# A change to a kernel

A Trainium2 kernel in Tile. Each change is traced through the code before it is run; then its result is given, and at the end why.

## The inputs

From the reference program:

~~~python
D_MODEL = 1024
BATCH = 1
SEQ = 256
DEPTH = 2
CTX_LEN = 256
GRID_W = 64
EPS = 1e-6
N_BRANCH = 4
BRANCH_W = 512
Q_BLOCK = 128
ROPE_BASE = 10000.0
MLA_HEADS = 8
MLA_NOPE = 64
MLA_ROPE = 32
MLA_V = 64
MLA_Q_RANK = 256
MLA_KV_RANK = 128
NA_HEADS = 8
NA_HEAD_DIM = 64
NA_WIN_R = 8
NA_WIN_C = 16
HY_WIDTH = 512
HY_ORDER = 2
HY_SHORT = 3
HY_EMB = 33
HY_FFN = 64
HY_TARGET = 1e-2
HY_FAST_DECAY_PCT = 0.3
HY_SLOW_DECAY_PCT = 1.5
GLA_HEADS = 4
GLA_DK = 64
GLA_DV = 128
GLA_GATE_RANK = 16
GLA_TAU = 16.0
GLA_CHUNK = 64
IN_TOTAL = (MLA_Q_RANK + MLA_KV_RANK + MLA_ROPE + MLA_HEADS * MLA_V
            + 4 * NA_HEADS * NA_HEAD_DIM + (HY_ORDER + 2) * HY_WIDTH
            + 2 * GLA_HEADS * GLA_DK + 2 * GLA_HEADS * GLA_DV + 2 * GLA_GATE_RANK
            + N_BRANCH * D_MODEL)
Z_NAMES = ('mla_z', 'na_z', 'hy_z', 'gla_z')
kernel_name = 'hybrid_parallel_mla_na_hyena_gla'
~~~

The reference program's inputs, by name, type and shape:

~~~text
x: float32 [1, 256, 1024]
c: float32 [1, 1024]
ctx: float32 [1, 256, 1024]
c_ctx: float32 [1024]
ada_w: float32 [2, 1024, 3072]
ada_b: float32 [2, 3072]
pre_g: float32 [2, 1024]
post_g: float32 [2, 1024]
w_in: float32 [2, 1024, 10688]
mla_q_norm: float32 [2, 256]
mla_w_uq: float32 [2, 256, 768]
mla_kv_norm: float32 [2, 128]
mla_w_ukv: float32 [2, 128, 1024]
na_rpb: float32 [2, 8, 15, 31]
hy_conv_w: float32 [2, 3, 1536]
hy_conv_b: float32 [2, 1536]
hy_pe_w1: float32 [2, 33, 64]
hy_pe_b1: float32 [2, 64]
hy_pe_freq: float32 [2, 2, 64]
hy_pe_w2: float32 [2, 64, 64]
hy_pe_b2: float32 [2, 64]
hy_pe_w3: float32 [2, 64, 2048]
hy_skip: float32 [2, 2, 512]
gla_wg2: float32 [2, 2, 16, 256]
gla_bg: float32 [2, 2, 256]
gla_norm: float32 [2, 128]
w_branch: float32 [2, 4, 512, 1024]
w_out: float32 [2, 1024, 1024]
~~~

## The kernel

This version passes the check below. Parts that the changes do not touch are left out, as marked.

~~~python
import math
from contextlib import ExitStack
import numpy as np
import concourse.bass as bass
import concourse.tile as tile
from concourse import mybir
F32 = mybir.dt.float32
F32R = mybir.dt.float32r
U8 = mybir.dt.uint8
AF = mybir.ActivationFunctionType
ALU = mybir.AluOpType
AX = mybir.AxisListType
P = 128
D = 1024
KT = D // P
SEQ = 256
CTX = 256
NTOK = CTX + SEQ
DEPTH = 2
GRID_W = 64
EPS = 1e-6
CHUNK = 64
# ... lines 23 to 36 left out
    for name, at in (
        [(z, _start(z)) for z in Z_NAMES]
        + [(f"na_{c}", _start("na_qkv") + 512 * i) for i, c in enumerate("qkv")]
        + [(f"hy_{c}", _start("hy_proj") + 512 * i) for i, c in enumerate(("x1", "x2", "u"))]
        + [("gla_qk", _start("gla_qk")), ("gla_v", _start("gla_v"))]
        + [(f"merge{i}", _start("merge") + 512 * i) for i in range(8)]
# ... lines 43 to 47 left out
for _n, _c in CHUNKS.items():
    CH_OFF[_n] = _o
    _o += D * len(_c)
W_TOTAL = _o
BY_CHANNEL = Z_NAMES + ("na_q", "na_k", "hy_x1", "hy_x2", "hy_u", "gla_qk")
# ... lines 53 to 59 stand in the diff
def _constants():
    f32 = np.float32
    out = {}
    out["ident"] = np.eye(P, dtype=f32)
    k = np.arange(128)[None, :] + 0.5
    j = np.arange(128)[:, None]
# ... lines 66 to 77 left out
    win = np.exp(-t_norm[:, None] * deltas[None, :]).astype(f32)
# ... lines 79 to 85 left out
    sign = np.repeat(np.array([-1.0, 1.0, -1.0, 1.0]), 8)
    sin = np.concatenate([np.zeros((CTX, 32)), np.sin(a4) * sign]).astype(f32)
    krt = np.stack([cos, sin])
    out["kr_tab"] = np.ascontiguousarray(krt[:, CTX:].reshape(2, 2, P, 32).transpose(2, 1, 0, 3))
    sc = 96.0 ** -0.5
    ev = np.concatenate([np.ones((64, NTOK)), cos.T, sin.T]) * sc
# ... lines 92 to 100 stand in the diff
    return out
def _pieces(w, k, n):
    b, rows, cols = w.shape
    return w.reshape(b, rows // (k * P), k, P, cols // n, n).transpose(0, 4, 1, 3, 2, 5).reshape(b, -1)
def _layout(x, c, ctx, c_ctx, ada_w, ada_b, pre_g, post_g, w_in, mla_q_norm, mla_w_uq, mla_kv_norm, mla_w_ukv, na_rpb,
            hy_conv_w, hy_conv_b, hy_pe_w1, hy_pe_b1, hy_pe_freq, hy_pe_w2, hy_pe_b2, hy_pe_w3, hy_skip, gla_wg2, gla_bg,
            gla_norm, w_branch, w_out):
    L = DEPTH
    f32 = np.float32
# ... lines 110 to 117 stand in the diff
        wi.append(_pieces(w_in[:, :, cols], *((KT, P) if name in BY_CHANNEL else (4, len(cols) // 2))))
    d["w_in"] = np.concatenate(wi, axis=1)
    d["w_branch"] = _pieces(w_branch.reshape(L * 4, 512, D), 4, 256).reshape(L, 4, 4, -1)
    d["w_out"] = _pieces(w_out, 4, 256).reshape(L, 8, -1)
    par = np.zeros((L, P, NPAR), f32)
    def put(name, a):
# ... lines 124 to 129 stand in the diff
    put("conv_b", hy_conv_b.reshape(L, 12, P).transpose(0, 2, 1))
    put("bg", gla_bg.reshape(L, 4, P).transpose(0, 2, 1))
    put("gla_norm", gla_norm[:, :, None])
    put("b1", hy_pe_b1[:, :, None])
    put("f1", hy_pe_freq[:, 0, :, None])
    put("b2", np.concatenate([hy_pe_b2, hy_pe_b2], axis=1)[:, :, None])
# ... lines 136 to 159 left out
    for r in range(2):
        wg[:, 16 * r : 16 * r + 16, r] = gla_wg2[:, r].reshape(L, 16, 2, P)
    d["wg2"] = wg
    return {k: np.ascontiguousarray(v) for k, v in d.items()}
TWO_PI = 2.0 * math.pi
PI_C1 = 6.28125
PI_C2 = float(np.float32(TWO_PI - PI_C1))
# ... lines 167 to 173 stand in the diff
class Block:
    def __init__(self, ctx, tc, dram, out):
        self.tc, self.nc, self.d, self.out = tc, tc.nc, dram, out
        pool = lambda name, bufs, **kw: ctx.enter_context(tc.tile_pool(name=name, bufs=bufs, **kw))
        self.const = pool("const", 1)
# ... lines 179 to 196 stand in the diff
        self.ab = [self.small.tile([P, 2, 2, KT], F32, tag=f"ab{l}", name=f"ab{l}") for l in range(DEPTH)]
    def spawn(self, gen, prio):
        t = Task(gen, prio, self.clock)
        i = len(self.tasks)
        while i and self.tasks[i - 1].prio > prio:
            i -= 1
        self.tasks.insert(i, t)
        return t
    def drive(self):
        while self.tasks:
            go, soon = None, None
            for t in self.tasks:
# ... lines 209 to 212 left out
                if t.ready <= self.clock:
                    go = t
                    break
                soon = t.ready if soon is None else min(soon, t.ready)
            if go is None:
                assert soon is not None, "tasks wait for one another"
# ... lines 219 to 229 left out
    def name(self, base):
        self.n += 1
        return f"{base}_{self.n}"
    def S(self, base="s", shape=(P, 512)):
        return self.s.tile(list(shape), F32, tag="s", name=self.name(base))
    def T(self, base="t", shape=(P, 512)):
        return self.tp.tile(list(shape), F32, tag="t", name=self.name(base))
    def M(self, base):
        return self.mg.tile([P, 2, 512], F32, tag="mg", name=self.name(base))
# ... lines 239 to 243 left out
    def t(self, cols, base="tiny"):
        return self.tiny.tile([P, cols], F32, tag=f"t{cols}", name=self.name(base))
    def ps(self, pool, base, shape=(P, 512)):
        return pool.tile(list(shape), F32, tag="ps", name=self.name(base))
    def mul(self, eng, out, a, b):
        eng.tensor_tensor(out=out, in0=a, in1=b, op=ALU.mult)
    def add(self, eng, out, a, b):
        eng.tensor_tensor(out=out, in0=a, in1=b, op=ALU.add)
    def sub(self, eng, out, a, b):
        eng.tensor_tensor(out=out, in0=a, in1=b, op=ALU.subtract)
    def stt(self, out, a, s, b, op0, op1):
        self.nc.vector.scalar_tensor_tensor(out=out, in0=a, scalar=s, in1=b, op0=op0, op1=op1)
    def ts(self, out, a, s1, op0, s2=None, op1=None, eng=None):
        kw = {} if op1 is None else {"op1": op1}
        (eng or self.nc.vector).tensor_scalar(out=out, in0=a, scalar1=s1, scalar2=s2, op0=op0, **kw)
    def mm(self, out, lhsT, rhs, start=True, stop=True, skip=False, cost=None):
        self.nc.tensor.matmul(out, lhsT, rhs, start=start, stop=stop, skip_group_check=skip)
        if cost is None:
            cols = 1
            for w in rhs.shape[1:]:
                cols *= w
# ... lines 265 to 273 stand in the diff
    def rstd(self, ss, cols, scale=1.0):
        nc = self.nc
        m, r = self.t(cols, "ms"), self.t(cols, "rstd")
        nc.gpsimd.tensor_scalar(out=m, in0=ss, scalar1=scale, scalar2=EPS, op0=ALU.mult, op1=ALU.add)
        nc.gpsimd.tensor_tensor(out=r, in0=m, in1=self.mhalf[:, :cols], op=ALU.pow)
        return r
    def split(self, hi, lo, src, lo_eng=None):
        self.nc.scalar.copy(hi, src)
        self.sub(lo_eng or self.nc.vector, lo, src, hi.bitcast(F32))
    def piece(self, src, k, n, spare=False):
        nc = self.nc
        raw = self.raw.tile([P, 1024], F32, tag="raw", name=self.name("raw"))
        nc.sync.dma_start(raw[:, : k * n], src.rearrange("(p f) -> p f", p=P))
        if spare:
            parts = [[self.s.tile([P, 512], F32R, tag="s", name=self.name("w")) for _ in range(2)] for _ in range(2)]
        else:
            parts = [self.wp.tile([P, 1024], F32R, tag=tag, name=self.name(tag)) for tag in ("wh", "wl")]
            parts = [(t[:, : k * n // 2], t[:, k * n // 2 : k * n]) for t in parts]
        out = []
        for f in range(2):
            hi, lo = (p[f] for p in parts)
            sl = slice(f * k * n // 2, (f + 1) * k * n // 2)
            nc.scalar.copy(hi, raw[:, sl])
            self.sub(nc.vector, lo, raw[:, sl], hi.bitcast(F32))
            out += [[t[:, i * n : i * n + n] for t in (hi, lo)] for i in range(k // 2)]
        return out
# ... lines 300 to 302 left out
    def w_tok(self, l, name, c, n=256):
        return self.rows([self.w_in(l, name, 2 * c + i, 4, n) for i in range(2)])
    @staticmethod
    def rows(halves):
        return sum(halves, []).__getitem__
    def hT(self, s, kt, a, b):
        hi, lo = self.h[s]
        return hi[:, kt, a:b], lo[:, kt, a:b]
    def tok(self, w, lhs, nk, s, base):
        ps = self.ps(self.pmm, base, (P, 2, 256))
        for i in range(2):
            for kt in range(nk):
                self.mm3(ps[:, i, :], lhs(s, kt, i * P, i * P + P), w(kt), kt == 0, kt == nk - 1)
                if kt % 2:
                    yield 0
        return ps
    def proj_chan(self, l, name, ct, streams):
        w = self.w_in(l, name, ct, KT, P)
        ps = self.ps(self.pmm, "pc")
# ... lines 322 to 327 left out
    def setup(self):
        nc, d = self.nc, self.d
        C = self.const
        cc = C.tile([P, KT, 2], F32, tag="cc", name="cc")
        nc.scalar.dma_start(cc, d["cc"])
        self.par = []
        self.mhalf = C.tile([P, 4], F32, tag="mhalf", name="mhalf")
        nc.gpsimd.memset(self.mhalf, -0.5)
        self.ones = C.tile([P, P], F32, tag="ones", name="ones")
        nc.gpsimd.memset(self.ones, 1.0)
        self.sv = C.tile([P, KT, 32], F32, tag="sv", name="sv")
        nc.gpsimd.memset(self.sv, 0.0)
        th = C.tile([P, KT, 2], F32, tag="th", name="th")
        nc.scalar.activation(th, cc, AF.Tanh, scale=0.5)
        self.ts(th, th, 0.5, ALU.mult, 0.5, ALU.add)
        self.mul(nc.vector, self.sv[:, :, 0:2], th, cc)
# ... lines 344 to 350 stand in the diff
            p = C.tile([P, NPAR], F32, tag=f"par{l}", name=f"par{l}")
            nc.scalar.dma_start(p, d["par"][l])
            self.par.append(p)
        self.ident = C.tile([P, P], F32, tag="ident", name="ident")
        nc.scalar.dma_start(self.ident, d["ident"])
        self.dft = C.tile([P, 8, P], F32, tag="dft", name="dft")
    def setup_rest(self):
        nc, d = self.nc, self.d
        C = self.const
        self.kr_tab = C.tile([P, 2, 2, 32], F32, tag="kr_tab", name="kr_tab")
        nc.scalar.dma_start(self.kr_tab, d["kr_tab"])
        self.causal = C.tile([P, 2, P], U8, tag="causal", name="causal")
        c32 = self.T("c32", (P, 2, P))
# ... lines 364 to 427 stand in the diff
        for half in range(2):
            sl = slice(half * 512, half * 512 + 512)
            pg = self.T("pg")
            nc.gpsimd.dma_start(pg, d["post_g"][l : l + 1, sl].to_broadcast([P, 512]))
            for s in streams:
                g = self.S("gate")
# ... lines 434 to 437 left out
    def norm_in(self, l, s, xt, delay=4.0):
        nc = self.nc
        yield delay
        v = 1 - s
        ab = self.ab[l]
        xn = []
        for i in range(2):
            ss = self.t(1, "ss")
            a = [self.T("xn"), self.T("xn")]
            ss2 = self.t(2, "ss2")
            for j in range(2):
                nc.scalar.activation(a[j], xt[j][:, i, :], AF.Square, accum_out=ss2[:, j : j + 1])
            self.add(nc.vector, ss, ss2[:, 0:1], ss2[:, 1:2])
            r = self.rstd(ss, 1, 1.0 / D)
# ... lines 452 to 462 stand in the diff
                for i in range(2):
                    self.tr(ps[:, kk, i * P : i * P + P], xn[i][kt // 4][:, (kt % 4) * P : (kt % 4) * P + P])
            h32 = self.T("h32", (P, 2, 256))
            for kk in range(2):
                a, b = (ab[:, v, i, 2 * q + kk : 2 * q + kk + 1] for i in (1, 0))
                if kk:
                    nc.scalar.activation(h32[:, kk, :], ps[:, kk, :], AF.Identity, scale=a, bias=b)
                else:
                    self.ts(h32[:, kk, :], ps[:, kk, :], a, ALU.mult, b, ALU.add)
            self.split(hi[:, 2 * q : 2 * q + 2, :], lo[:, 2 * q : 2 * q + 2, :], h32, nc.vector if q % 2 else nc.gpsimd)
            self.h[s] = (hi, lo)
            self.hq[s] = q + 1
# ... lines 475 to 481 stand in the diff
        self.stt(r, k, -PI_C1, arg, ALU.mult, ALU.add)
        self.stt(arg, k, -PI_C2, r, ALU.mult, ALU.add)
        self.stt(r, k, -PI_C3, arg, ALU.mult, ALU.add)
        self.ts(r, r, PI_MAX, ALU.min, -PI_MAX, ALU.max)
        nc.scalar.activation(arg, r, AF.Sin)
# ... lines 487 to 494 stand in the diff
    def filter_in(self, l, n):
# ... lines 496 to 511 stand in the diff
        nc, d = self.nc, self.d
        (pos, w), win, *more = loaded or (self.filter_mlp(l), None)
        yield 4.0
        ps = self.ps(self.pa, "f1")
        self.mm(ps[:64, 0:256], w[:33, 0:64], pos[:33, 0:256])
# ... lines 517 to 519 left out
        ps = self.ps(self.pa, "f2")
        self.mm(ps[:, 0:256], w[:64, 64:192], a1[:64])
        a2 = self.sin_of(ps[:, 0:256], l, "b2", "f2")
        hl = self.small.tile([P, 256], F32R, tag="a2", name=self.name("a2"))
        nc.scalar.copy(hl, a2)
        self.sub(nc.vector, hl[64:128], a2[64:128], hl.bitcast(F32)[64:128])
        a2 = hl.rearrange("p (j e) -> p e j", e=2)
# ... lines 527 to 533 stand in the diff
                w3 = w3s[dr]
                hi, lo = self.F("w3h", F32R, "gh"), self.F("w3l", F32R, "gl")
                nc.scalar.copy(hi, w3)
                nc.gpsimd.memset(lo[64:128].bitcast(F32), 0.0)
                self.sub(nc.vector, lo[:64], w3[:64], hi.bitcast(F32)[:64])
                parts.append((hi, lo))
# ... lines 540 to 582 left out
    def zgate(self, l, name, outs, merge_tiles=False):
# ... lines 584 to 603 left out
        ps = self.ps(self.pa, "sc")
# ... lines 605 to 615 left out
        pp = self.ps(self.pt, "pt", (P, 4, P))
# ... lines 617 to 624 left out
    def attention(self, outs, qk, v, bias, ys, g, ct):
        last = None
        for s in outs:
            nk = 256 if s == 0 else 512
            units, pts = [], []
            for h in range(2):
                pt = [self.T("pt", (P, 2, 256)) for _ in range(nk // 256)]
                for i in range(2):
                    yield lambda: sum(not u.done for u in self.units) < 3
                    q, k = qk(h, s * 256 + i * P, nk)
                    u = self.spawn(self.unit(q, k, nk, bias[h][:, i, :] if s == 1 and bias is not None else None,
                                             [t[:, :, i * P : i * P + P] for t in pt]), 0)
                    self.units = [w for w in self.units if not w.done] + [u]
                    units.append(u)
                    yield 0
                pts.append(pt)
            last = self.spawn(self.values(units, pts, v, ys, g, ct, s), 0)
# ... lines 642 to 649 stand in the diff
                self.mm(py[64 * h : 64 * h + 64, 0:256], v(b, ct * P + 64 * h, ct * P + 64 * h + 64), pts[h][b // 2][:, b % 2, :],
                        b == 0, b == nb - 1, cost=0.22)
        sl = slice(s * 256, s * 256 + 256)
        self.gated(ys, ct, py[:, 0:256], g()[ct][:, sl], sl)
        yield 2.5
    def gated(self, ys, ct, src, g, sl):
        nc = self.nc
# ... lines 657 to 662 stand in the diff
        xt, kr, junk = self.T("xt"), self.T("kr"), self.T("junk")
        ss = self.t(2, "lss")
        if full:
            nc.scalar.activation(junk[:, 0:256], ps[:, 0:256], AF.Square, scale=1.0 / 16, accum_out=ss[:, 0:1])
# ... lines 667 to 681 left out
        sl = slice(tt * P, tt * P + P)
# ... lines 683 to 694 left out
    def mla(self, l, outs, g, ys):
# ... lines 696 to 702 left out
        ks = [self.S("ke"), self.S("ko")]
# ... lines 704 to 707 left out
        for tt in range(4):
# ... lines 709 to 715 left out
        for ct in range(4):
# ... lines 717 to 723 left out
            qs = []
# ... lines 725 to 761 left out
    def na(self, l, outs, qs, ks, v, g, ys):
        nc, d = self.nc, self.d
        for ct in range(4):
            bias = []
            for h in range(2):
                b = self.T("nab", (P, 2, 256))
                nc.gpsimd.dma_start(b, d["na_bias"][l, 2 * ct + h])
                bias.append(b)
            yield lambda: len(ks) > ct
            yield 1.5
            yield from self.attention(outs, lambda h, t0, nk: (qs[ct][h][:, t0 : t0 + P], ks[ct][:, 0:nk]), v, bias, ys, g, ct)
        yield lambda: all(t.done for t in self.pvs)
    def short_conv(self, l, which, ps, ct, outs, keep=False):
# ... lines 775 to 784 left out
    def hyena_in(self, l, name, which, outs, o):
        nc = self.nc
        ys = []
# ... lines 788 to 813 left out
    def hyena(self, l, outs, u, x1, g2, ys):
        nc = self.nc
        for n in range(2):
# ... lines 817 to 821 left out
            for s in outs:
# ... lines 823 to 863 left out
                else:
                    sl = slice(s * 256, s * 256 + 256)
# ... lines 866 to 893 left out
    def gla(self, l, outs, qkv, g, ys):
# ... lines 895 to 924 left out
        ss = {}
        for tt in o:
# ... lines 927 to 929 left out
        for tt in o:
# ... lines 931 to 944 left out
    def gla_dir(self, p, r, outs, la, q, k, v, o):
# ... lines 946 to 975 left out
        ps = self.ps(self.pt, "ktp", (P, 4, P))
        for tt in range(4):
# ... lines 978 to 982 left out
        for par in range(2):
            for c in order[:-1]:
                if c % 2 != par:
                    continue
                rows = slice(64 * par, 64 * par + 64)
# ... lines 988 to 994 left out
        for n, c in enumerate(order[:-1]):
            src = kv[c % 2][:, (c // 2) * P : (c // 2) * P + P]
# ... lines 997 to 1008 left out
        for s in outs:
# ... lines 1010 to 1012 left out
            for i in range(2):
                tt = 2 * s + i
                for h in range(2):
                    self.mm(ps[:, i, h, :], kt_[:, tt * P : tt * P + P], qp[h][:, tt * P : tt * P + P])
            nc.vector.copy_predicated(at.rearrange("p i h t -> p (i h) t"), self.causal[:, r, :].unsqueeze(1).to_broadcast([P, 4, P]),
                                      ps.rearrange("p i h t -> p (i h) t"))
            yield 0.5
# ... lines 1020 to 1026 stand in the diff
                    self.mm(po[:, i, h, :], at[:, i, h, :], v(tt, (2 * p + h) * P, (2 * p + h) * P + P), i == 0 and h == 0, False, skip=True)
            for i in range(2):
                tt = 2 * s + i
                for cc in range(2):
                    c = 2 * tt + cc
# ... lines 1032 to 1035 left out
            for i in range(2):
                dst = o[2 * s + i][:, 2 * p * P : 2 * p * P + 2 * P]
                src = po[:, i].rearrange("p h t -> p (h t)")
# ... lines 1039 to 1043 left out
    def merge_gates(self, l, i, c, outs):
        w = self.w_tok(l, f"merge{2 * i + c // 2}", c % 2)
        gates = {}
        for s in outs:
            ps = yield from self.tok(w, self.hT, KT, s, "pj")
# ... lines 1049 to 1069 stand in the diff
        if s not in mT:
            mT[s] = (self.hp.tile([P, KT, 256], F32R, tag=f"hh{s}", name=self.name("mh")),
                     self.hp.tile([P, KT, 256], F32R, tag=f"hl{s}", name=self.name("ml")))
        hi, lo = mT[s]
        for i in range(2):
            ps = self.ps(self.pt, "mt", (P, 4, P))
            for kk in range(4):
                self.tr(ps[:, kk, :], merged[s, half][:, i, kk * P : kk * P + P])
            hv, lv = hi[:, 4 * half : 4 * half + 4, i * P : i * P + P], lo[:, 4 * half : 4 * half + 4, i * P : i * P + P]
            nc.scalar.activation(hv, ps, AF.Copy, scale=0.25)
# ... lines 1080 to 1143 stand in the diff
        if l == 0:
            self.rest = self.spawn(self.ada_rest(), 2)
        gates = yield from self.gate_list(l, 0, (0, 1), outs)
        yield lambda: mla.done
# ... lines 1148 to 1153 left out
        for c in (2, 3):
            gates = yield from self.gate_list(l, 0, (c,), outs)
            yield from self.merge_list(l, 0, (c,), gates, ys, merged, True)
        ys = self.ytiles()
        box[0], box[1] = ys
        gz["gla"] = yield from self.zgate(l, "gla_z", outs)
        gates = yield from self.gate_list(l, 3, range(4), outs)
# ... lines 1161 to 1172 left out
        gz["na"] = yield from self.zgate(l, "na_z", outs)
        gates = yield from self.gate_list(l, 2, range(4), outs)
        yield lambda: hy.done
        yield from self.merge_list(l, 2, range(4), gates, ysh, merged, False)
        vs = yield from self.tok_values(l, "na_v")
# ... lines 1178 to 1241 stand in the diff
        self.spawn(layers(), 5)
        with self.tc.manual_schedule(engines={mybir.EngineType.PE}):
            self.drive()
# ... lines 1245 to 1258 left out
~~~

## The check

Each version is built for the chip and then run in the instruction-level simulator with its race detector on. The run must end, and the outputs must be finite and agree with the reference within bounds. A version can fail by a data race, a semaphore race, a deadlock, NaN or inf, wrong values, a read of memory that it has not written, or a refusal by the build. The simulator fills memory that was never written with NaN and refuses most reads of bytes that still belong to an earlier tile. Tile gives a tile its slot at its first write; tiles of one tag take their slots in the order in which the code first writes them, while other ready work may be reordered; a deadlock over slots is found when the kernel is built. The race detector takes semaphore waits and drains, with what follows from them, as order. Queue order serves between TensorE's matmuls and transposes, except in the row-tile case below; on another engine it does not order a compute instruction's write after an earlier compute instruction's read, whatever the distance. It also counts as data races, when nothing orders them, two engines on one PSUM bank and 32-partition quadrant, reads included; two matmuls from different row tiles of one tiling mode into one bank and quadrant; and two Pool instructions in which different Q7 cores both read or both write the same 16 partitions, the cores being counted from each operand's start partition. A wait on an engine's compute instruction covers its earlier compute instructions. Most reads of SBUF or PSUM bytes last written under another tensor's name are refused, padding included.

## Change 1, to the kernel above

~~~diff
--- before.py
+++ after.py
@@ -53,7 +53,7 @@
 PAR = {}
 _o = 0
 for _n, _w in (("pre_g", 8), ("q_norm", 2), ("kv_norm", 1), ("conv_w", 36), ("conv_b", 12), ("bg", 4), ("gla_norm", 1),
-               ("b1", 1), ("f1", 1), ("b2", 1), ("f2", 1)):
+               ("b1", 1), ("f1", 1), ("b2", 1), ("f2", 1), ("ada_b", 16), ("sel", 2)):
     PAR[_n] = (_o, _w)
     _o += _w
 NPAR = _o
@@ -92,9 +92,6 @@
     od = np.concatenate([cos.T, sin.T, np.ones((64, NTOK))]) * sc
     out["q_tab"] = np.ascontiguousarray(np.stack([ev, od], axis=1)[:, :, CTX:].astype(f32))
     out["q_ctx"] = np.ascontiguousarray(np.stack([ev, od], axis=1)[:, :, 0].astype(f32))
-    m = np.ones((P, NTOK), f32)
-    m[:, ::CHUNK] = 0
-    out["scan_mask"] = m
     a, b = np.arange(P)[:, None], np.arange(P)[None, :]
     same = a // CHUNK == b // CHUNK
     out["causal"] = np.stack([same & (a <= b), same & (a >= b)], axis=1).astype(f32)
@@ -110,8 +107,8 @@
     d = {}
     d["xin"] = np.concatenate([ctx[0], x[0]], axis=0).reshape(4, P, D)
     d["cc"] = np.stack([c[0].reshape(KT, P).T, c_ctx.reshape(KT, P).T], axis=2)
-    d["ada_w"] = ada_w
-    d["ada_b"] = np.repeat(ada_b.reshape(L, 3, 4, 256), 32, axis=2)
+    d["ada_w"] = ada_w.reshape(L, 2, 4, P, 3, 4, 256).transpose(0, 4, 5, 1, 3, 2, 6)
+    d["gate_b"] = np.stack([ada_b[:, 2 * D :]] * 2, axis=1)
     d["post_g"] = post_g
     wi = []
     for name, cols in CHUNKS.items():
@@ -124,6 +121,8 @@
         o, w = PAR[name]
         par[:, : a.shape[1], o : o + w] = a
     put("pre_g", pre_g.reshape(L, KT, P).transpose(0, 2, 1))
+    put("ada_b", ada_b[:, : 2 * D].reshape(L, 16, P).transpose(0, 2, 1))
+    put("sel", np.stack([(np.arange(P) % 32 == v)[None].repeat(L, 0) for v in range(2)], axis=2))
     put("q_norm", mla_q_norm.reshape(L, 2, P).transpose(0, 2, 1))
     put("kv_norm", mla_kv_norm.reshape(L, 1, P).transpose(0, 2, 1))
     put("conv_w", hy_conv_w.reshape(L, 3 * 12, P).transpose(0, 2, 1))
@@ -167,7 +166,7 @@
 PI_C3 = float(np.float32(TWO_PI - PI_C1 - PI_C2))
 PI_MAX = 3.1415925
 MAGIC = 12582912.0
-ADA_AT, ADA_STEP = (5.5, 30.0), 1.5
+ADA_AT = (6.0, 9.0, 18.0, 21.0, 29.0, 32.0, 35.0, 38.0)
 class Task:
     def __init__(self, gen, prio, ready):
         self.gen, self.prio, self.ready, self.cond, self.done = gen, prio, ready, None, False
@@ -179,18 +178,17 @@
         self.small = pool("small", 1)
         self.hp = pool("hp", 1)
         self.mg = pool("mg", 4)
-        self.raw = pool("raw", 2)
+        self.raw = pool("raw", 3)
         self.wp = pool("wp", 4)
         self.gt = pool("gt", 8)
         self.gy = pool("gy", 4)
         self.s = pool("s", 20)
-        self.tp = pool("tp", 14)
+        self.tp = pool("tp", 15)
         self.tiny = pool("tiny", 6)
         self.dr = pool("dr", 1, space=bass.MemoryType.DRAM)
-        self.pmm = pool("pmm", 3, space=bass.MemoryType.PSUM)
-        self.pa = pool("pa", 2, space=bass.MemoryType.PSUM)
+        self.pmm = pool("pmm", 2, space=bass.MemoryType.PSUM)
+        self.pa = pool("pa", 4, space=bass.MemoryType.PSUM)
         self.pt = pool("pt", 2, space=bass.MemoryType.PSUM)
-        self.py = pool("py", 1, space=bass.MemoryType.PSUM)
         self.n = 0
         self.clock = 0.0
         self.tasks = []
@@ -265,9 +263,9 @@
             cost = cols / 2400 if rhs.dtype == F32R else 4 * max(cols, 64) / 2400
         self.clock += cost
     def mm3(self, out, l, r, start, stop):
-        self.mm(out, l[0], r[0], start=start, stop=False)
-        self.mm(out, l[0], r[1], start=False, stop=False)
-        self.mm(out, l[1], r[0], start=False, stop=stop)
+        self.mm(out, l[0], r[0], start, False, skip=True)
+        self.mm(out, l[0], r[1], False, False, skip=True)
+        self.mm(out, l[1], r[0], False, stop, skip=True)
     def tr(self, out, in_):
         self.nc.tensor.transpose(out, in_, self.ident)
         self.clock += 0.107
@@ -344,7 +342,7 @@
         self.filt = [self.dr.tile([2, 4, P, 512], F32, tag=f"filt{l}", name=f"filt{l}") for l in range(DEPTH)]
         self.gate = [self.dr.tile([2, D], F32, tag=f"gate{l}", name=f"gate{l}") for l in range(DEPTH)]
         self.xres = self.dr.tile([4, P, D], F32, tag="xres", name="xres")
-    def ident_load(self):
+    def load_first(self):
         nc, d = self.nc, self.d
         C = self.const
         for l in range(DEPTH):
@@ -364,64 +362,69 @@
         nc.scalar.dma_start(c32, d["causal"])
         nc.gpsimd.tensor_copy(self.causal, c32)
         self.scan_mask = C.tile([P, NTOK], F32, tag="scan_mask", name="scan_mask")
-        nc.scalar.dma_start(self.scan_mask, d["scan_mask"])
+        nc.gpsimd.memset(self.scan_mask, 1.0)
+        nc.gpsimd.memset(self.scan_mask[:, ::CHUNK], 0.0)
         self.q_ctx = C.tile([P, 2], F32, tag="q_ctx", name="q_ctx")
         nc.scalar.dma_start(self.q_ctx, d["q_ctx"])
     def pp(self, l, name, i=0, rows=P):
         o, _ = PAR[name]
         return self.par[l][:rows, o + i : o + i + 1]
-    def ada_load(self, l, part, kt, first):
-        src = self.d["ada_w"][l, kt * P : (kt + 1) * P, part * D : (part + 1) * D]
-        if not first or part == 0 and kt < 2:
-            r = self.raw.tile([P, D], F32, tag="raw", name=self.name("adaw"))
-            self.nc.sync.dma_start(r, src)
-            return r[:, 0:512], r[:, 512:1024]
-        r = self.wp.tile([P, D], F32, tag=("wh", "wl")[kt % 2], name=self.name("adaw"))
-        self.nc.sync.dma_start(r, src)
-        return r[:, 0:512], r[:, 512:1024]
-    def ada(self, l, part, pieces=None):
-        nc, d = self.nc, self.d
-        rows = self.small.tile([P, 256], F32, tag=f"rows{part}", name=self.name("rows"))
-        nc.gpsimd.dma_start(rows, d["ada_b"][l, part])
-        for kt in range(KT):
-            if pieces:
-                w = pieces[kt]
-                yield max(0.0, ADA_AT[part] + ADA_STEP * kt - self.clock)
-            else:
-                w = self.ada_load(l, part, kt, False)
-                yield 7.0
-            if kt == 0 or not pieces:
-                ps = self.ps(self.pmm if pieces else self.pa, "ada")
-            for j in range(4):
-                self.mm(ps[32 * j : 32 * j + 32, 0:256], self.sv[:, kt, :], w[j // 2][:, (j % 2) * 256 : (j % 2) * 256 + 256],
-                        kt == 0 or not pieces, kt == KT - 1 or not pieces, skip=True, cost=0.16)
-            if kt == KT - 1 or not pieces:
-                self.add(nc.vector, rows, rows, ps[:, 0:256])
-            if not pieces:
-                yield 5.0
+    def ada_load(self, l, part, j, half, tile):
+        self.nc.sync.dma_start(tile, self.d["ada_w"][l, part, j, half].rearrange("p k n -> p (k n)"))
+        return tile
+    def ada_raw(self):
+        return self.raw.tile([P, 1024], F32, tag="raw", name=self.name("adaw"))
+    def ada_mm(self, half, w, ps, start, stop):
+        for g in range(4):
+            self.mm(ps[32 * g : 32 * g + 32, 0:256], self.sv[:, 4 * half + g, :], w[:, g * 256 : g * 256 + 256], start, stop, skip=True, cost=0.13)
+    def ada_sum(self, l, part, j, rows):
+        nc = self.nc
+        o, _ = PAR["sel"]
+        sel = self.par[l][:, o : o + 2]
+        ps = self.ps(self.pt, "adat")
         if part == 2:
-            for v in range(2):
-                for j in range(4):
-                    nc.gpsimd.dma_start(self.gate[l][v, j * 256 : j * 256 + 256], rows[32 * j + v : 32 * j + v + 1, :])
+            self.mm(ps[0:2, 0:256], sel, rows)
+            t = self.T("gb")
+            nc.gpsimd.dma_start(t[0:2, 0:256], self.d["gate_b"][l, :, j * 256 : j * 256 + 256])
+            self.add(nc.vector, t[0:2, 256:512], ps[0:2, 0:256], t[0:2, 0:256])
+            nc.gpsimd.dma_start(self.gate[l][:, j * 256 : j * 256 + 256], t[0:2, 256:512])
             return
-        yield 1.0
-        ps = self.ps(self.pt, "adat")
         for b in range(2):
-            self.tr(ps[:, b * P : b * P + P], rows[:, b * P : b * P + P])
-        view = ps[:, 0:256].rearrange("p (b j w) -> p j b w", b=2, j=4)
-        for v in range(2):
-            dst = self.ab[l][:, v, part, :].rearrange("p (j b) -> p j b", j=4)
-            src = view[:, :, :, v]
-            if part == 0:
-                nc.vector.tensor_copy(dst, src)
-            else:
-                o, w = PAR["pre_g"]
-                pre = self.par[l][:, o : o + w].rearrange("p (j b) -> p j b", j=4)
-                self.stt(dst, src, 1.0, pre, ALU.add, ALU.mult)
-        yield 1.0
+            self.mm(ps[:, 2 * b : 2 * b + 2], rows[:, b * P : b * P + P], sel)
+        dst = self.ab[l][:, :, part, 2 * j : 2 * j + 2]
+        cols = lambda name, i: self.par[l][:, PAR[name][0] + i : PAR[name][0] + i + 2].unsqueeze(1).to_broadcast([P, 2, 2])
+        self.add(nc.vector, dst, ps[:, 0:4].rearrange("p (b v) -> p v b", b=2), cols("ada_b", 8 * part + 2 * j))
+        if part == 1:
+            self.stt(dst, dst, 1.0, cols("pre_g", 2 * j), ALU.add, ALU.mult)
+    def ada_first(self, pieces):
+        for j in range(4):
+            for part in range(2):
+                yield max(0.0, ADA_AT[2 * j + part] - self.clock)
+                ps = self.ps(self.pa, "ada")
+                for half in range(2):
+                    self.ada_mm(half, pieces[j, part, half], ps, half == 0, half == 1)
+                rows = self.T("rows")
+                self.nc.vector.tensor_copy(rows[:, 0:256], ps[:, 0:256])
+                yield 0.8
+                self.ada_sum(0, part, j, rows[:, 0:256])
+            self.abq[0] = j + 1
     def ada_rest(self):
         for l, part in ((0, 2), (1, 0), (1, 1), (1, 2)):
-            yield from self.ada(l, part)
+            for j in range(4):
+                rows = self.small.tile([P, 256], F32, tag="rows", name=self.name("rows"))
+                for half in range(2):
+                    w = self.ada_load(l, part, j, half, self.ada_raw())
+                    yield 7.0
+                    ps = self.ps(self.pa, "ada")
+                    self.ada_mm(half, w, ps, True, True)
+                    if half:
+                        self.add(self.nc.vector, rows, rows, ps[:, 0:256])
+                    else:
+                        self.nc.vector.tensor_copy(rows, ps[:, 0:256])
+                    yield 5.0
+                self.ada_sum(l, part, j, rows)
+            if l == 1 and part == 1:
+                self.abq[1] = 4
     def gates(self, l, streams):
         nc, d = self.nc, self.d
         out = {s: [] for s in streams}
@@ -452,11 +455,13 @@
             for j in range(2):
                 self.ts(a[j], xt[j][:, i, :], r, ALU.mult)
             xn.append(a)
-        yield lambda: self.ab_done[l]
         hi = self.hp.tile([P, KT, 256], F32R, tag=f"hh{s}", name=self.name("hh"))
         lo = self.hp.tile([P, KT, 256], F32R, tag=f"hl{s}", name=self.name("hl"))
         yield 5.0
         for q in range(4):
+            if self.abq[l] <= q:
+                yield lambda: self.abq[l] > q
+                yield 0.8
             ps = self.ps(self.pt, "ht", (P, 2, 256))
             for kk in range(2):
                 kt = 2 * q + kk
@@ -475,7 +480,8 @@
             yield 1.0
     def sin_of(self, ps, l, bn, fn):
         nc = self.nc
-        arg, k, r = (t[:, 0:256] for t in (self.S("arg"), self.S("argk"), self.S("argr")))
+        t, u = self.T("arg"), self.T("argr")
+        arg, k, r = t[:, 0:256], t[:, 256:512], u[:, 0:256]
         self.ts(arg, ps, self.pp(l, bn), ALU.add, self.pp(l, fn), ALU.mult)
         self.ts(k, arg, 1.0 / TWO_PI, ALU.mult, MAGIC, ALU.add)
         self.ts(k, k, MAGIC, ALU.subtract)
@@ -487,8 +493,9 @@
         return arg
     def filter_mlp(self, l):
         nc, d = self.nc, self.d
-        pos, w = self.S("pos"), self.S("w12")
-        nc.scalar.dma_start(pos[:33, 0:256], d["pos"])
+        t = self.T("pos")
+        pos, w = t[:, 0:256], t[:, 256:448]
+        nc.scalar.dma_start(pos[:33], d["pos"])
         nc.scalar.dma_start(w[:33, 0:64], d["w1"][l])
         nc.scalar.dma_start(w[:64, 64:192], d["w2"][l])
         return pos, w
@@ -496,16 +503,16 @@
         nc, d = self.nc, self.d
         w3 = []
         for dr in range(2):
-            w3.append(self.S("w3"))
+            w3.append((self.T if l else self.S)("w3"))
             col = (n * 2 + dr) * 512
             nc.sync.dma_start(w3[dr], d["w3"][l, :, col : col + 512])
-        skip = self.S("skip")
+        skip = (self.T if l else self.S)("skip")
         nc.scalar.dma_start(skip, d["skip"][l, n : n + 1, :].to_broadcast([P, 512]))
         return skip, w3
-    def window(self):
+    def window(self, alloc):
         win = []
         for e in range(2):
-            win.append(self.S("win"))
+            win.append(alloc("win"))
             self.nc.sync.dma_start(win[e], self.d["window"][e])
         return win
     def filters(self, l, loaded=None):
@@ -527,7 +534,7 @@
         yield 6.0
         for n in range(2):
             f, ab = {}, {}
-            win = win or self.window()
+            win = win or self.window(self.T)
             skip, w3s = more[n] if more else self.filter_in(l, n)
             parts = []
             for dr in range(2):
@@ -642,8 +649,8 @@
             self.pvs.append(last)
         return last
     def values(self, units, pts, v, ys, g, ct, s):
-        yield lambda: all(u.done for u in units)
-        py = self.ps(self.py, "y")
+        yield lambda: all(u.done for u in units) and g() and self.filt_task.done
+        py = self.ps(self.pa, "y")
         nb = 2 * len(pts[0])
         for b in range(nb):
             for h in range(2):
@@ -657,6 +664,19 @@
         y = self.T("y32")
         self.mul(nc.vector, y[:, sl], src, g)
         self.split(ys[0][ct][:, sl], ys[1][ct][:, sl], y[:, sl], nc.gpsimd)
+    def latent_in(self, l, ws, streams, outs, lats):
+        ps = {2 * s + i: self.ps(self.pa if s == 1 - l else self.pmm, "pa") for s in streams for i in range(2)}
+        for q in range(4):
+            for tt in ps:
+                yield lambda: self.hq[tt // 2] > q
+                if q == 0 and tt % 2 == 0:
+                    yield 1.5
+                for a, b in ((0, 224), (224, 448)) if tt // 2 in outs else ((256, 448),):
+                    for kt in (2 * q, 2 * q + 1):
+                        w = [t[:, a % 224 : a % 224 + b - a] for t in ws[1 - a // 224](kt)]
+                        self.mm3(ps[tt][:, a:b], self.hT(tt // 2, kt, tt % 2 * P, tt % 2 * P + P), w, kt == 0 and (a, b) != (224, 448), kt == KT - 1)
+        for tt in ps:
+            lats.append(self.spawn(self.latents(l, ps[tt], tt, tt // 2 in outs), 0))
     def latents(self, l, ps, tt, full):
         nc = self.nc
         s = tt // 2
@@ -1020,7 +1040,7 @@
         yield 4.0
         for s in outs:
             at = ats[s]
-            po = self.ps(self.py, "go", (P, 2, 2, P))
+            po = self.ps(self.pa, "go", (P, 2, 2, P))
             for i in range(2):
                 tt = 2 * s + i
                 for h in range(2):
@@ -1049,21 +1069,17 @@
             gates[s] = self.G("gt", (P, 2, 256))
             self.nc.scalar.activation(gates[s], ps, AF.Tanh, scale=0.5)
         return gates
-    def merge(self, l, i, c, gates, ys, merged, first, after=None):
-        nc, d = self.nc, self.d
-        w = self.rows([self.piece(d["w_branch"][l, i, c], 4, 256)])
-        for s in gates:
-            lhs = lambda s, kt, a, b: [y[kt][:, s * 256 + a : s * 256 + b] for y in ys]
-            ps = yield from self.tok(w, lhs, 4, s, "br")
-            dst = merged[s, c // 2][:, :, (c % 2) * 256 : (c % 2) * 256 + 256]
-            g = gates[s]
-            if first:
-                self.stt(dst, g, 1.0, ps, ALU.add, ALU.mult)
-            else:
-                self.stt(g, g, 1.0, ps, ALU.add, ALU.mult)
-                self.add(nc.gpsimd if after is None else nc.vector, dst, dst, g)
-            if after:
-                after(s)
+    def branch_w(self, l, i, c):
+        return self.rows([self.piece(self.d["w_branch"][l, i, c], 4, 256)])
+    def merge_one(self, w, s, c, g, ys, merged, first, eng=None):
+        lhs = lambda s, kt, a, b: [y[kt][:, s * 256 + a : s * 256 + b] for y in ys]
+        ps = yield from self.tok(w, lhs, 4, s, "br")
+        dst = merged[s, c // 2][:, :, (c % 2) * 256 : (c % 2) * 256 + 256]
+        if first:
+            self.stt(dst, g, 1.0, ps, ALU.add, ALU.mult)
+        else:
+            self.stt(g, g, 1.0, ps, ALU.add, ALU.mult)
+            self.add(eng or self.nc.gpsimd, dst, dst, g)
     def turn_merged(self, s, half, merged, mT):
         nc = self.nc
         yield 2.5
@@ -1080,64 +1096,69 @@
             self.stt(lv, ps, 0.25, hv.bitcast(F32), ALU.mult, ALU.subtract)
             yield 0.3
         yield 1.6
-    def project_out(self, l, outs, mT, turns, done):
+    def project_out(self, l, streams, mT, turns, gate):
         nc, d = self.nc, self.d
-        o = {}
-        ss = {(s, i): self.t(4, "pss") for s in outs for i in range(2)}
-        ws = [self.rows([self.piece(d["w_out"][l, 2 * c + i], 4, 256, c > 1) for i in range(2)]) for c in range(4)]
-        for s in outs:
-            for c in range(4):
-                yield lambda: turns[s, 0].done and turns[s, 1].done
-                if c % 2 == 0:
-                    o[s, c // 2] = self.M("o")
-                lhs = lambda s, kt, a, b: [t[:, kt, a:b] for t in mT[s]]
-                ps = yield from self.tok(ws[c], lhs, KT, s, "wo")
-                for i in range(2):
-                    junk = self.T("junk")
-                    nc.scalar.activation(junk[:, 0:256], ps[:, i, :], AF.Square, accum_out=ss[s, i][:, c : c + 1])
-                nc.vector.tensor_copy(o[s, c // 2][:, :, (c % 2) * 256 : (c % 2) * 256 + 256], ps)
-            done(s, [o[s, 0], o[s, 1]], [ss[s, 0], ss[s, 1]])
-    def residual(self, l, s, o, ss, gate):
-        nc, d = self.nc, self.d
-        for i in range(2):
-            tt = 2 * s + i
-            s1 = self.t(1, "ss")
-            nc.vector.tensor_reduce(out=s1, in_=ss[i], axis=AX.X, op=ALU.add)
-            r = self.rstd(s1, 1, 1.0 / D)
-            for half in range(2):
-                sl = slice(half * 512, half * 512 + 512)
-                x = self.T("x")
-                nc.gpsimd.dma_start(x, (d["xin"] if l == 0 else self.xres)[tt][:, sl])
-                y = o[half][:, i, :]
-                self.stt(y, y, r, gate[half], ALU.mult, ALU.mult)
-                self.add(nc.gpsimd if half else nc.vector, y, y, x)
-                if l == DEPTH - 1:
-                    nc.sync.dma_start(self.out[i][:, sl], y)
-                elif s == 1:
-                    nc.gpsimd.dma_start(self.xres[tt][:, sl], y)
+        ws = {c: self.rows([self.piece(d["w_out"][l, 2 * c + i], 4, 256, c > 1) for i in range(2)]) for c in (2, 3, 0, 1)}
+        for s in streams:
+            o = {}
+            for i in range(2):
+                tt = 2 * s + i
+                ss = self.t(2, "pss")
+                x = [self.T("x") for _ in range(2)]
+                for half in range(2):
+                    nc.gpsimd.dma_start(x[half], (d["xin"] if l == 0 else self.xres)[tt][:, half * 512 : half * 512 + 512])
+                if i == 0:
+                    ps = {half: self.ps(self.pmm, "wo") for half in (1, 0)}
+                for step in (0, 1) if i == 0 else ((0, 1),):
+                    for half in (1, 0):
+                        if i:
+                            ps[half] = self.ps(self.pmm, "wo")
+                        for k in (step,) if i == 0 else step:
+                            yield lambda: turns[s, k].done
+                            for c in range(2):
+                                for kt in range(4 * k, 4 * k + 4):
+                                    self.mm3(ps[half][:, c * 256 : c * 256 + 256], [t[:, kt, i * P : i * P + P] for t in mT[s]],
+                                             ws[2 * half + c](kt), kt == 0 and c == 0, kt == KT - 1)
+                                    if kt % 2:
+                                        yield 0
+                        if i == 0 and step == 0:
+                            continue
+                        if i == 0:
+                            o[half] = self.M("o")
+                        junk = self.T("junk")
+                        nc.scalar.activation(junk, ps[half], AF.Square, accum_out=ss[:, half : half + 1])
+                        self.mul(nc.vector, o[half][:, i, :], ps[half], gate[s][half])
+                s1 = self.t(1, "ss")
+                self.add(nc.vector, s1, ss[:, 0:1], ss[:, 1:2])
+                r = self.rstd(s1, 1, 1.0 / D)
+                for half in (1, 0):
+                    sl = slice(half * 512, half * 512 + 512)
+                    y = o[half][:, i, :]
+                    self.stt(y, y, r, x[half], ALU.mult, ALU.add)
+                    if l == DEPTH - 1:
+                        nc.sync.dma_start(self.out[i][:, sl], y)
+                    elif s == 1:
+                        nc.gpsimd.dma_start(self.xres[tt][:, sl], y)
+            if l < DEPTH - 1:
+                self.spawn(self.norm_in(l + 1, s, [o[0], o[1]]), 0)
     def layer(self, l):
         nc, d = self.nc, self.d
         outs = (0, 1) if l < DEPTH - 1 else (1,)
         merged = {}
         self.units, self.pvs = [], []
-        ws = [self.w_tok(l, "A", c, 224) for c in range(2)]
         self.cqT = [self.S("cqT"), self.S("cqT")]
         self.ckvT, self.rotT, self.glrT = self.S("ckvT"), self.S("rotT"), self.S("glrT")
         lats = []
-        for tt in range(4):
-            full = tt // 2 in outs
-            ps = self.ps(self.pmm, "pa")
-            for a, b in ((0, 224), (224, 448)) if full else ((256, 448),):
-                for kt in range(KT):
-                    yield lambda: self.hq[tt // 2] > kt // 2
-                    w = [t[:, a % 224 : a % 224 + b - a] for t in ws[a // 224](kt)]
-                    self.mm3(ps[:, a:b], self.hT(tt // 2, kt, tt % 2 * P, tt % 2 * P + P), w, kt == 0, kt == KT - 1)
-            lats.append(self.spawn(self.latents(l, ps, tt, full), 0))
+        ws = [self.w_tok(l, "A", c, 224) for c in (1, 0)]
+        for g in ((0, 1),) if l == 0 else ((1,), (0,)):
+            a = self.spawn(self.latent_in(l, ws, g, outs, lats), 0)
+            if g[0] in outs:
+                yield lambda: a.done
         gz = {}
         ys = self.ytiles()
         def start_mla():
-            yield lambda: all(t.done for t in lats)
-            yield from self.mla(l, outs, lambda: gz["mla"], ys)
+            yield lambda: len(lats) == 4 and all(t.done for t in lats)
+            yield from self.mla(l, outs, lambda: gz.get("mla"), ys)
         mla = self.spawn(start_mla(), 1)
         gz["mla"] = yield from self.zgate(l, "mla_z", outs, True)
         qkv = yield from self.gla_in(l, outs)
@@ -1178,64 +1199,65 @@
         qs, ks = [], []
         ysn = self.ytiles()
         self.units, self.pvs = [], []
-        na = self.spawn(self.na(l, outs, qs, ks, vs, lambda: gz["na"], ysn), 1)
+        na = self.spawn(self.na(l, outs, qs, ks, vs, lambda: gz.get("na"), ysn), 1)
         yield from self.na_qk(l, outs, qs, ks)
         gates = yield from self.gate_list(l, 1, range(4), outs)
         yield lambda: na.done
         mT, turns = {}, {}
         gate = self.gates(l, outs)
-        yield from self.merge_list(l, 1, (0,), gates, ysn, merged, False)
-        for half in range(2):
-            def after(s):
-                turns[s, half] = self.spawn(self.turn_merged(s, half, merged, mT), 0)
-            yield from self.merge_list(l, 1, (2 * half + 1,), gates, ysn, merged, False, after)
-            if half == 0:
-                yield from self.merge_list(l, 1, (2,), gates, ysn, merged, False)
+        wb = [self.branch_w(l, 1, c) for c in range(4)]
+        for s in outs[::-1]:
+            for c in range(4):
+                yield from self.merge_one(wb[c], s, c, gates[c][s], ysn, merged, False, nc.vector)
+                if c % 2:
+                    turns[s, c // 2] = self.spawn(self.turn_merged(s, c // 2, merged, mT), 0)
         if l == 0:
             yield lambda: self.rest.done
-            self.ab_done[1] = True
         self.h, self.hq = {}, [0, 0]
-        self.norms = []
-        def done(s, o, ss):
-            self.residual(l, s, o, ss, gate[s])
-            if l < DEPTH - 1:
-                self.norms.append(self.spawn(self.norm_in(l + 1, s, o), 0))
-        yield from self.project_out(l, outs, mT, turns, done)
         if l == 0:
-            self.spawn(self.filters(1), 2)
+            self.filt_task = self.spawn(self.filters(1), 2)
+        yield from self.project_out(l, outs[::-1], mT, turns, gate)
     def gate_list(self, l, i, cs, outs):
         gates = {}
         for c in cs:
             gates[c] = yield from self.merge_gates(l, i, c, outs)
         return gates
-    def merge_list(self, l, i, cs, gates, ys, merged, first, after=None):
+    def merge_list(self, l, i, cs, gates, ys, merged, first):
         for c in cs:
-            yield from self.merge(l, i, c, gates[c], ys, merged, first, after)
+            w = self.branch_w(l, i, c)
+            for s in gates[c]:
+                yield from self.merge_one(w, s, c, gates[c][s], ys, merged, first)
     def main(self):
         nc, d = self.nc, self.d
         self.setup()
-        self.h, self.hq = {}, [0, 0]
-        self.ab_done = [False, False]
+        self.h, self.hq, self.abq = {}, [0, 0], [0, 0]
         loaded = [self.filter_mlp(0)]
-        self.ident_load()
-        pieces = [[self.ada_load(0, 0, kt, True) for kt in range(KT)]]
-        loaded += [self.window(), self.filter_in(0, 0), self.filter_in(0, 1)]
-        nc.sync.dma_start(self.dft, d["dft"])
+        self.load_first()
+        pieces = {}
+        def ada(j, alloc):
+            for part in range(2):
+                for half in range(2):
+                    pieces[j, part, half] = self.ada_load(0, part, j, half, alloc(half))
+        early = lambda half: self.wp.tile([P, 1024], F32, tag=("wh", "wl")[half], name=self.name("adaw"))
+        ada(0, early)
         xt = {}
         for s in range(2):
             for j in range(2):
                 xt[s, j] = self.M("x0")
                 nc.sync.dma_start(xt[s, j], d["xin"][2 * s : 2 * s + 2, :, j * 512 : j * 512 + 512].rearrange("t p n -> p t n"))
-        pieces.append([self.ada_load(0, 1, kt, True) for kt in range(KT)])
-        def first_ada():
-            for part in range(2):
-                yield from self.ada(0, part, pieces[part])
-                if part == 0:
-                    self.setup_rest()
-            self.ab_done[0] = True
-        self.spawn(first_ada(), 0)
-        self.spawn(self.filters(0, loaded), 1)
-        self.norms = [self.spawn(self.norm_in(0, s, [xt[s, 0], xt[s, 1]], 20.0), 0) for s in range(2)]
+        ada(1, early)
+        loaded += [self.window(self.S), self.filter_in(0, 0), self.filter_in(0, 1)]
+        nc.sync.dma_start(self.dft, d["dft"])
+        def later():
+            yield 8.0
+            for j in (2, 3):
+                ada(j, lambda half: self.ada_raw())
+            yield from self.ada_first(pieces)
+            self.setup_rest()
+        self.spawn(later(), 0)
+        for s in range(2):
+            self.spawn(self.norm_in(0, s, [xt[s, 0], xt[s, 1]], 12.0), 0)
+        self.filt_task = self.spawn(self.filters(0, loaded), 1)
         def layers():
             for l in range(DEPTH):
                 yield from self.layer(l)
~~~

### Trace

1. The hunks in order:
- PAR gains `ada_b` (16) and `sel` (2).
- `scan_mask` moves from DRAM to two Pool memsets.
- `ada_w` is repacked, and `gate_b` replaces `ada_b` in DRAM.
- Pools: raw 2→3, tp 14→15; PSUM pmm 3→2, pa 2→4, py removed.
- `mm3` passes `skip=True`.
- The ada functions are rewritten: `ada_mm`, `ada_sum`, `ada_first`, `ada_rest`, with `abq` counters.
- `norm_in` waits per q.
- `sin_of`, `filter_mlp`, `filter_in` and `window` move S tiles to T.
- `values` waits on `g()` and `filt_task`, and its PSUM comes from pa.
- New `latent_in`; `po` comes from pa.
- Merge is split; `project_out` now includes the residual.
- `filters(1)` starts before `project_out`; `main` reorders its loads.

2. Ada layout. `reshape(L, 2, 4, P, 3, 4, 256).transpose(0, 4, 5, 1, 3, 2, 6)` gives [l, part, j, half, p, g, n], so one tile is [128, 4·256]. `ada_mm` puts k-tile 4·half+g into quadrant g, rows 0 and 1 non-zero. `sel` is `p % 32 == v`, so the product with `rows` sums the four quadrants. The sum over all eight k-tiles is complete.

3. Do its PSUM flags lose a partial sum? In `ada_first` half 0 starts and half 1 adds. The Trainium skill's PSUM page states that a start clears one bank over the written quadrants only, so the start in quadrant 1 leaves quadrant 0 alone. All operands use 128 rows, so there are no different row tiles. In `ada_rest` each half has its own bank, first copied and then added to `rows`. Closed.

4. `ada_sum`, parts 0 and 1: `ps[:, 2 * b : 2 * b + 2]` is [p, v] for block b; the view "p (b v) -> p v b" matches `ab[:, :, part, 2j:2j+2]`. Bias columns are 8·part+2j+b, as `put("ada_b")` lays them. Part 1 forms (scale+1)·pre_g. The second start clears bits, not data, and nothing is added afterwards. Part 2 fills `t[0:2, 0:256]` by DMA, writes 256:512, and stores that; only written bytes are read. VectorE has one PSUM input.

5. Can the wp slots deadlock? `early` takes four wh and four wl: j=0 the first two of each, j=1 the others. At clock 0 the layer emits pieces A1, A2 (chunk 1) and A3, A4 (chunk 0), each waiting for one released wh/wl pair. Latent q=0 reads A3 and A1; A3 needs `pieces[1, 0, *]`, released by the j=1, part 0 matmuls.

PE order is manual, so are those emitted before latent q=0? `norm_in` is ready at 12 and after `yield 5.0` at 17. Four transposes take it to about 17.4, then `latent_in` adds 1.5, so no earlier than 18.9. `ADA_AT[2]` is 18, and `later` precedes it in the list at equal priority. The ada matmuls come first. q=2 reads A4 and A2 but needs `abq` of 3, after j=1 and j=2. No cycle.

6. Raw, three slots. First-write order is A1 to A4, then eight tiles for j=2 and 3. A1 and A2 free after j=0, A3 and A4 after j=1, then each pair of ada tiles after its own matmuls. The z-gate pieces come only after `a.done`, past j=3. This follows PE order throughout.

7. Is `kr_tab` read before it exists? `setup_rest` moved to the end of `later`. Latents are spawned after q=3, hence after `abq[0]` becomes 4. Between that assignment and `setup_rest` there is no yield, so it runs in the same step.

8. `latent_in` accumulation: for a full tile, (0,224) at kt=0 starts and clears the bank; (224,448) at kt=0 has no start, finds clear bits and overwrites. For (256,448) alone the start is present. Weight index: a=0 gives `ws[1]`, chunk 0; a=224 or 256 gives `ws[0]`, chunk 1, with 256%224=32, columns 32:224. Right.

The four banks are two of pmm and two of pa, leaving two pa for filters and ada. Ada's copy is emitted right after its matmuls. Whether filters holds two pa banks over a yield lies in lines left out.

9. `project_out`: at i=0 both halves open in the two pmm banks; start only at kt=0, c=0, and c=1 overwrites on cleared bits. Step 1 adds kt 4 to 7 after `turns[s, 1].done`. At i=1 one bank is opened per half. All merge matmuls were emitted earlier, so pmm is free. `o` takes mg slots from `merged[s, *]`, whose transposes are emitted before that wait passes. Then y = (ps·gate)·r + x, equal to the former product; the squares still come from ps.

10. S slots: gates 2·2=4 plus spare weights 2·2·4=16 make 20 of 20. Does `filters(1)`, now alongside, take an S tile? The printed calls use T when l=1, and `sin_of` and `filter_mlp` use T. The rest is left out. wp: `wb` fills 4+4, and c=0,1 follow once its matmuls, all emitted before, finish.

11. T, 15 slots. First layer: xn 8, pos 1, arg pair 2, leaving four for rows and h32, each consumed in its own or the next step. In the second layer the filter holds two windows and three inputs, plus norm tiles that are freed stream by stream. Could `values`, held for `filt_task.done`, pile up pt tiles? Up to four per ct in layer 1; a pile-up would need the filter to outlast latents and MLA preparation, and it starts before `project_out`. Nothing printed shows that, though the margin is unproved.

12. Other reads. The layer-1 `norm_in` overwrites hh/hl of a stream only after that stream's `project_out` has been emitted. `abq[1]` is 4 before `rest.done`. The mask's two memsets are a tracked write after write. PSUM totals 2+4+2=8 banks. SBUF grows by 4 KiB raw, 2 KiB tp and the wider `par` tiles, less 2 KiB of rows; the total cannot be formed from the printed lines.

13. Weighing: arithmetic, flags and tile lifetimes agree. The riskiest new access is the wp slot hand-over from ada tiles to the layer's first weights, closed by `ADA_AT` 18 against the earliest latent matmul at 18.9. A slot deadlock in T or pa through unseen lines is the remaining risk, then space. The forecast is that it passes.

Verdict before the run: it passes the check (chance of passing: 69 in 100).

### Result

The version passed the check.

## Why change 1 passed

A near version deadlocked:

~~~text
DeadlockException: Deadlock detected!
Tile wh_1818_10522 (needed by I-10524, InstTensorCopy from kernel.py::294) is waiting for a slot of tag 'wh' of pool 'wp' (bufs=4); all of that tag's slots are held by wh_1722_10074, wh_1725_10082, wh_1778_10303, wh_1813_10486.
Tile raw_1875_10734 (needed by I-10735, InstDMACopy from kernel.py::284) is waiting for a slot of tag 'raw' of pool 'raw' (bufs=3); all of that tag's slots are held by raw_1817_10520, raw_1836_10593, raw_1846_10639.
Tile pa_1784_10327 (needed by I-10356, InstMatmult from kernel.py::258) is waiting for a slot of tag 'ps' of pool 'pmm' (bufs=2); all of that tag's slots are held by pa_1783_10326, pc_1780_10309.
[cut]
~~~

From that version to this one (the hunks that bear on the fault; 8 others are left out):

~~~diff
--- before.py
+++ after.py
@@ -664,5 +666,5 @@
         self.split(ys[0][ct][:, sl], ys[1][ct][:, sl], y[:, sl], nc.gpsimd)
     def latent_in(self, l, ws, streams, outs, lats):
-        ps = {2 * s + i: self.ps(self.pa if s and len(streams) > 1 else self.pmm, "pa") for s in streams for i in range(2)}
+        ps = {2 * s + i: self.ps(self.pa if s == 1 - l else self.pmm, "pa") for s in streams for i in range(2)}
         for q in range(4):
             for tt in ps:
@@ -673,5 +675,5 @@
                     for kt in (2 * q, 2 * q + 1):
                         w = [t[:, a % 224 : a % 224 + b - a] for t in ws[1 - a // 224](kt)]
-                        self.mm3(ps[tt][:, a:b], self.hT(tt // 2, kt, tt % 2 * P, tt % 2 * P + P), w, kt == 0, kt == KT - 1)
+                        self.mm3(ps[tt][:, a:b], self.hT(tt // 2, kt, tt % 2 * P, tt % 2 * P + P), w, kt == 0 and (a, b) != (224, 448), kt == KT - 1)
         for tt in ps:
             lats.append(self.spawn(self.latents(l, ps[tt], tt, tt // 2 in outs), 0))
@@ -1117,5 +1119,5 @@
                                 for kt in range(4 * k, 4 * k + 4):
                                     self.mm3(ps[half][:, c * 256 : c * 256 + 256], [t[:, kt, i * P : i * P + P] for t in mT[s]],
-                                             ws[2 * half + c](kt), kt == 0, kt == KT - 1)
+                                             ws[2 * half + c](kt), kt == 0 and c == 0, kt == KT - 1)
                                     if kt % 2:
                                         yield 0
~~~

The place most open to breaking is the PSUM pool of layer 1's late stream. There `((1,), (0,))` makes two groups, and only stream 1 meets `yield lambda: a.done`. Stream 0 runs beside the z-gate work, which takes its own banks from pmm, two slots.

The near version wrote `self.pa if s and len(streams) > 1 else self.pmm`. By that line stream 0 took pmm in any group, and with one stream per group stream 1 took pmm too. The message shows it: pa_1784, needed by I-10356, waits while pa_1783 and pc_1780 hold both slots. PE order is fixed by `manual_schedule`, so the matmuls that would finish those holders likely stand behind I-10356. The waits of wh_1818 and raw_1875 belong to later instructions and are likely consequences; the message is cut.

The passing line `self.pa if s == 1 - l else self.pmm` sends stream 0 of layer 1 to pa, four slots. The rule of slots comes from the code and the message.

The near version also started both column ranges of a bank at kt 0, in `latent_in` and `project_out`. By the PSUM page of the Trainium skill the second start clears the first range's bits, and its next matmul overwrites. The build stopped first, so this is not run; `(a, b) != (224, 448)` and `c == 0` remove it.

On a chip. No chip run of this version is shown, and a pass in the simulator leaves that open.

The trace in hindsight. Steps 8 and 9 closed the accumulation risk with the right lines. Step 8 counted two pmm and two pa banks, which holds for both layers, but did not test stream 0 of layer 1 against the projections running beside it, where the near version stuck. Steps 8, 10 and 11 left the filter's pa, S and T use to left-out lines; the pass settles those doubts for the build, and the SBUF total of step 12 too. Step 5's wp hand-over is sound.

To carry over. When a task is left running beside others under a fixed PE order, list for each layer which PSUM pool its long-held accumulators take and whether work beside it draws on the same slots. When column ranges of one bank are interleaved, check that only the first matmul starts.
